# A change to a kernel

A Trainium2 kernel in raw Bass. Each change is traced through the code before it is run; then its result is given, and at the end why.

## The inputs

From the reference program:

~~~python
D_MODEL = 1024
BATCH = 1
SEQ = 2048
DEPTH = 1
DEC_BATCH = 8
DEC_SEQ = 8
PAST_LEN = 16384
PAGE_SIZE = 128
MIX_WIDTH = D_MODEL
CONV_DIM = MIX_WIDTH // 2
CONV_GROUPS = 8
CONV_W = 3
HGRN_DIM = MIX_WIDTH - CONV_DIM
HGRN_HEAD_DIM = 128
HGRN_HEADS = HGRN_DIM // HGRN_HEAD_DIM
HGRN_CHUNK = 64
IN_PROJ_DIM = 3 * CONV_DIM + 4 * HGRN_DIM
N_GROUPS = 4
EXPERTS_PER_GROUP = 8
N_EXPERTS = N_GROUPS * EXPERTS_PER_GROUP
TOP_K = 2
D_EXPERT = D_MODEL // 4
MOE_BLOCK = 128
LN_EPS = 1e-5
RMS_EPS = 1e-6
DEEPNORM_ALPHA = (2 * DEPTH) ** 0.25
DEEPNORM_BETA = (8 * DEPTH) ** -0.25
kernel_name = "hymba_conv_hgrn2_hmoe_deepnorm_step"
_drawn_inputs = setup_inputs
def setup_inputs(seed: int = 0) -> dict:
    key = jax.random.key(seed)
    ks = jax.random.split(key, 20)
    f32 = jnp.float32
    nrm = lambda k, shape, s: jax.random.normal(k, shape, f32) * s
    return {
        "x_prompt": nrm(ks[0], (BATCH, SEQ, D_MODEL), 1.0),
        "x_sample": nrm(ks[1], (DEC_BATCH, DEC_SEQ, D_MODEL), 1.0),
        "state_conv": nrm(ks[2], (DEPTH, DEC_BATCH, CONV_W - 1, CONV_DIM), 1.0),
        "state_hgrn": nrm(ks[3], (DEPTH, DEC_BATCH, HGRN_HEADS, HGRN_HEAD_DIM, HGRN_HEAD_DIM), 0.5),
        "c_prompt": nrm(ks[4], (BATCH, D_MODEL), 1.0),
        "c_sample": nrm(ks[5], (DEC_BATCH, D_MODEL), 1.0),
        "hgrn_lb_logits": nrm(ks[6], (DEPTH, HGRN_DIM), 0.5),
        "w_mod": nrm(ks[7], (DEPTH, D_MODEL, 6 * D_MODEL), 0.5 * D_MODEL ** -0.5),
        "b_mod": nrm(ks[8], (DEPTH, 6 * D_MODEL), 0.02),
        "w_in": nrm(ks[9], (DEPTH, D_MODEL, IN_PROJ_DIM), D_MODEL ** -0.5),
        "conv_w": nrm(ks[10], (DEPTH, CONV_W, CONV_DIM), CONV_W ** -0.5),
        "gnorm_w": 1.0 + nrm(ks[11], (DEPTH, HGRN_HEAD_DIM), 0.02),
        "w_out": nrm(ks[12], (DEPTH, MIX_WIDTH, D_MODEL), DEEPNORM_BETA * MIX_WIDTH ** -0.5),
        "ln_g": 1.0 + nrm(ks[13], (DEPTH, 2, D_MODEL), 0.02),
        "ln_b": nrm(ks[14], (DEPTH, 2, D_MODEL), 0.02),
        "w_router_group": nrm(ks[15], (DEPTH, D_MODEL, N_GROUPS), D_MODEL ** -0.5),
        "w_router_expert": nrm(ks[16], (DEPTH, D_MODEL, N_EXPERTS), D_MODEL ** -0.5),
        "w_e_gate": nrm(ks[17], (DEPTH, N_EXPERTS, D_MODEL, D_EXPERT), D_MODEL ** -0.5),
        "w_e_up": nrm(ks[18], (DEPTH, N_EXPERTS, D_MODEL, D_EXPERT), D_MODEL ** -0.5),
        "w_e_down": nrm(ks[19], (DEPTH, N_EXPERTS, D_EXPERT, D_MODEL), DEEPNORM_BETA * D_EXPERT ** -0.5),
    }
def setup_inputs(seed=0):
    import zlib
    import numpy as np
    out = dict(_drawn_inputs(seed))
    spreads = {}
    factors = {'state_hgrn': 6.848, 'gnorm_w': 112.337, 'state_conv': 4.267}
    for name, (base, spread) in spreads.items():
        noise = np.random.default_rng([zlib.crc32(name.encode()), seed]).standard_normal(out[name].shape)
        drawn = base * np.exp(spread * noise) if base else spread * noise
        out[name] = __import__('jax').numpy.asarray(drawn.astype(out[name].dtype))
    for name, factor in factors.items():
        out[name] = (out[name] * factor).astype(out[name].dtype)
    return out
~~~

## The kernel

This version passes the check below. Parts that the changes do not touch are left out, as marked.

~~~python
import math
from contextlib import ExitStack
import numpy as np
import concourse.bass as bass
from concourse import mybir
P = 128
D = 1024
KT = D // P
SEQ = 2048
DEC_B = 8
DEC_L = 8
NSAMP = DEC_B * DEC_L
# ... lines 13 to 27 left out
NE = 32
# ... lines 29 to 57 left out
def wait_apart(eng, sem, value, tick):
    eng.wait_ge(sem, value)
    eng.sem_inc(tick, 1)
# ... lines 61 to 72 left out
        sem = lambda name: ctx.enter_context(nc.semaphore(name))
# ... lines 74 to 283 left out
        sem = lambda name: ctx.enter_context(nc.semaphore(name))
# ... lines 285 to 1026 left out
def output_programs(nc, io, keep, scr, ctx, octx):
# ... lines 1028 to 1030 left out
    ident, neg_half, R = keep["ident"], keep["neg_half"], keep["R"]
    logits = R["logits"]
    BATCH = ((0, 4), (4, 8), (8, 12), (12, 16), (16, TILES))
    T = TILES
    LAST = T - 1
    sb = lambda name, shape, dt=F32: octx.enter_context(nc.sbuf_tensor(name, shape, dt))
    ps = lambda name, shape: octx.enter_context(nc.psum_tensor(name, shape, F32))
    sem = lambda name: ctx.enter_context(nc.semaphore(name))
# ... lines 1039 to 1060 left out
    rstd = sb("rstd", [P, 1])
# ... lines 1062 to 1075 left out
        sem(n) for n in ("prod2", "pm_read", "z_rdy", "var_rdy", "rs_rdy", "x1_rdy", "u2_rdy"))
# ... lines 1077 to 1081 left out
        sem(n) for n in ("gd_rdy", "gs_rdy", "dm_rdy", "w_rdy", "mm_rdy", "rk_rdy", "dest_rdy", "sc_out"))
# ... lines 1083 to 1087 left out
    def rows_of(t):
        return NSAMP if t == LAST else P
    def sync(sp):
# ... lines 1091 to 1130 left out
        for s in range(2):
            n_out = 16 * (LAST // 2 + (1 - s))
# ... lines 1133 to 1195 left out
    def gpsimd(pool):
# ... lines 1197 to 1199 left out
        pool.memset(logits[:, LAST, :], 0.0)
# ... lines 1201 to 1216 left out
        pool.memset(R["valid"][NSAMP:P, LAST:T], 0.0)
# ... lines 1218 to 1225 left out
        def root(t):
            n = rows_of(t)
            pool.wait_ge(var_rdy, t + 1)
            pool.tensor_tensor(rstd[0:n, :], ve[0:n, :], neg_half[0:n, 0:1], ALU.pow).then_inc(rs_rdy, 1)
# ... lines 1230 to 1242 left out
        for t in range(T):
            root(t)
            if t < LAST:
# ... lines 1246 to 1259 left out
    def tensor(pe):
# ... lines 1261 to 1307 left out
        for t in range(2, T):
# ... lines 1309 to 1315 left out
            if 3 < t < LAST:
# ... lines 1317 to 1320 left out
            for k in range(KT // 2, KT):
                if k == KT - 1 and 3 < t < LAST:
# ... lines 1323 to 1327 left out
            elif 3 < t < LAST:
                fold_halves(t - 3)
        for t in range(LAST - 3, T):
# ... lines 1331 to 1335 left out
    def vector(dve):
# ... lines 1337 to 1343 left out
        def residual(t):
# ... lines 1345 to 1347 left out
            if t == LAST:
# ... lines 1349 to 1360 left out
        def norm(t):
# ... lines 1362 to 1368 left out
            dve.scalar_tensor_tensor(x1[0:n, s, :], z[0:n, :], rstd[0:n, :], ln1[0:n, 1, :], ALU.mult, ALU.add).then_inc(x1_rdy, 1)
        def modulate_last():
            n, s, u = NSAMP, LAST % 2, u2s[LAST % UR]
            dve.wait_ge(u2_out[LAST % UR], 16 * (LAST // UR))
            dve.wait_ge(uT_ps, LAST - UR + 1)
# ... lines 1374 to 1421 left out
            dve.wait_ge(lg_sb, b)
            pick_groups(dve, R, a, b, gd_rdy)
            pick_first(dve, R, a, b)
            pick_second(dve, R, a, b, dm_rdy, mm_rdy)
            place_rows(dve, R, rk, a, b, gs_rdy, w_rdy, rk_rdy, i, dest_rdy)
    return {"sync": sync, "scalar": scalar, "gpsimd": gpsimd, "tensor": tensor, "vector": vector}
def gate_up_w(buf, s):
    return buf[:, bass.ds(s, 1), 0:KT * 2 * DE].rearrange("p a (k f) -> p (a k) f", k=KT // 2)
def load_gate_up(eng, io, keep, e, s):
    eng.dma_start(gate_up_w(keep["gu_raw"], s), io["w_e_gu"][bass.ds(e, 1)].rearrange("e k p f -> p (e k) f")).then_inc(keep["wgu_in"], 16)
def w_slot(buf, s, lo, hi):
    return buf[:, bass.ds(s, 1), lo:hi].rearrange("p a w -> p (a w)")
def split_high(act, keep, e, a, s, r):
    lo, hi = a * KT * DE, (a + 1) * KT * DE
    act.activation(w_slot(keep["gu_hi"], s, lo, hi), w_slot(keep["gu_raw"], r, lo, hi), ACT.Copy).then_inc(keep["gu_h"], 1)
def split_low(dve, keep, e, a, s, r):
    lo, hi = a * KT * DE, (a + 1) * KT * DE
    dve.wait_ge(keep["gu_h"], 2 * e + (a + 1))
    dve.tensor_tensor(w_slot(keep["gu_lo"], s, lo, hi), w_slot(keep["gu_raw"], r, lo, hi),
                      w_slot(keep["gu_hi"], s, lo, hi).bitcast(F32), ALU.subtract).then_inc(keep["gu_l"], 1)
X_GU, X_DN = 2 * KT * DE // D, DE // P
XKEPT = RAW * X_GU + (RAW - 1) * X_DN
def x1_slot(keep, t):
    i = t % XKEPT
    buf, per = (keep["gu_raw"], X_GU) if i < RAW * X_GU else (keep["dn_w"], X_DN)
    i -= 0 if i < RAW * X_GU else RAW * X_GU
    return buf[:, (NE - RAW + i // per) % RAW, (i % per) * D:(i % per + 1) * D]
def load_x1(eng, keep, scr, t, n):
    eng.dma_start(x1_slot(keep, t)[0:n, :], scr["x1"][t * P:t * P + n, :]).then_inc(keep["x1_in"][t % XKEPT], 16)
def load_down(eng, io, keep, e, s):
    eng.dma_start(keep["dn_w"][:, bass.ds(s, 1), :].rearrange("p a (k n) -> p (a k) n", k=DE // P),
                  io["w_e_down"][0, bass.ds(e, 1)].rearrange("e (k p) n -> p (e k) n", p=P)).then_inc(keep["wd_in"], 16)
def expert_phase(nc, io, keep, scr, outs, ectx, output):
    R = keep["R"]
    T = TILES
    ident, blk_tab, exp_tab = keep["ident"], keep["blk_tab"], keep["exp_tab"]
    gu_hi, gu_lo, dn_w, gu_l = keep["gu_hi"], keep["gu_lo"], keep["dn_w"], keep["gu_l"]
    wgu_in, wd_in = keep["wgu_in"], keep["wd_in"]
    KD = DE // P
    GU = 2 * DE
    WG = KT * GU
    AHEAD = 4
    RING = 8
    MAXB = 2 * TILES + NE
    with ExitStack() as ctx:
        sb = lambda name, shape, dt=F32: ectx.enter_context(nc.sbuf_tensor(name, shape, dt))
        ps = lambda name, shape: ectx.enter_context(nc.psum_tensor(name, shape, F32))
        sem = lambda name: ctx.enter_context(nc.semaphore(name))
        xg = sb("xg", [P, 2, D])
        x_hi = sb("x_hi", [P, 2, KT * P], F32R)
        x_lo = sb("x_lo", [P, 2, KT * P], F32R)
        gsig = sb("gsig", [P, DE])
        gsil = sb("gsil", [P, DE])
        hh = sb("hh", [P, DE])
        hhT = sb("hhT", [P, KD, P])
        y_sb = sb("y_sb", [P, 2, D])
        ids_ring = sb("ids_ring", [P, RING, 4], I32)
        ids_now = sb("ids_now", [P, 4], I32)
        ids_cur = sb("ids_cur", [P, 2, 4], I32)
        ecap, pidx, base = R["ecap"], R["pidx"], R["base"]
        cnt = sb("cnt", [P, NE])
        cnt_i = sb("cnt_i", [P, NE], I32)
        nb_i = sb("nb_i", [P, NE], I32)
        nb = sb("nb", [P, NE])
        cum = sb("cum", [P, 2, NE])
        cmp_, cmp2 = sb("cmp_", [P, NE]), sb("cmp2", [P, NE])
        eg, gst = sb("eg", [P, 1]), sb("gst", [P, 1])
        odd = sb("odd", [1, 1], I32)
        tab_f = sb("tab_f", [P, 2])
        rk = ps("rk_last", [P, 512])
        g2_in, ln_in = sem("g2_in"), sem("ln2_in")
        dest_rdy, sc_out = keep["dest_rdy"], keep["sc_out"]
        tab_rdy, tab_ps, tab_sb = sem("tab_rdy"), sem("tab_ps"), sem("tab_sb")
        ph = ps("ph", [P, 2, 512])
        px = ps("pxe", [P, 1024])
        pht = ps("pht", [P, 512])
        py = ps("py", [P, 1024])
        ids_in, xg_in, y_out = sem("ids_in"), sem("xg_in"), sem("y2_out")
        xT_ps, x_h, x_l = sem("xTe_ps"), sem("xe_h"), sem("xe_l")
        gu, sig, h_rdy = sem("gu_done"), sem("sig_done"), sem("h_rdy")
# ... lines 1502 to 1507 stand in the diff
        def blocks_before(eng, e):
            return eng.value_load(exp_tab[0:1, bass.ds(e, 1)], min_val=0, max_val=MAXB)
        def expert_loop(eng, split_gu, block_work):
            def expert(e, gu_next, final=False):
                first = blocks_before(eng, e)
                last = eng.snap(eng.value_load(exp_tab[0:1, bass.ds(e + 1, 1)], min_val=1, max_val=MAXB) - 1)
                with eng.If_lt(eng.to_reg(first), eng.to_reg(last)):
                    with eng.Fori(first, last) as g:
                        block_work(g, None)
                if gu_next is not None:
                    split_gu(gu_next, 0, last)
                block_work(last, gu_next, final)
            with eng.Fori(0, NE - 2) as e:
                expert(e, e + 2)
            expert(NE - 2, None)
            expert(NE - 1, None, True)
        ectx.close()
        combine = combine_programs(nc, keep, scr, outs, ctx)
        with nc.Block() as block:
            @block.sync
            def _(sp):
                def gate_up(e, s):
                    if not (isinstance(e, int) and e < RAW):
                        wait_apart(sp, gu_l, 2 * (e - RAW) + 2, tick)
                    wait_apart(sp, wgu_in, 16 * e, tick)
                    load_gate_up(sp, io, keep, e, s)
                def down(e, s):
                    if not (isinstance(e, int) and e < RAW):
                        wait_apart(sp, dn, blocks_before(sp, e - (RAW - 1)) + 1, tick)
                    wait_apart(sp, wd_in, 16 * e, tick)
                    load_down(sp, io, keep, e, s)
                output["sync"](sp)
                for e in range(RAW):
                    if e:
                        sp.wait_ge(xg_in, 16)
                        for landed in (wgu_in, wd_in):
                            sp.wait_ge(landed, 16 * e)
                    load_gate_up(sp, io, keep, e, e)
                    load_down(sp, io, keep, e, e)
                sp.dma_start(keep["ln2"][:, 0, :], row_bcast(io["ln_g"][0, 1], P)).then_inc(ln_in, 16)
                sp.dma_start(keep["ln2"][:, 1, :], row_bcast(io["ln_b"][0, 1], P)).then_inc(ln_in, 16)
                sp.dma_start(keep["gate_p"][:, :], row_bcast(scr["mod"][0, 3 * D:4 * D], P)).then_inc(g2_in, 16)
                for b in range(DEC_B):
                    sp.dma_start(keep["gate_s"][b * DEC_L:(b + 1) * DEC_L, :],
                                 row_bcast(scr["mod"][b + 1, 3 * D:4 * D], DEC_L)).then_inc(g2_in, 16)
                sp.wait_ge(g2_in, 16 * (1 + DEC_B))
                sp.wait_ge(ln_in, 32)
                sp.wait_ge(tab_sb, 1)
                sp.wait_ge(xg_in, 32)
                gate_up(3, 0)
                with sp.Fori(4, NE) as e:
                    gate_up(e, sp.snap(e % RAW))
                    down(e - 1, sp.snap((e - 1) % RAW))
                down(NE - 1, (NE - 1) % RAW)
                for t in range(RAW * X_GU):
                    sp.wait_ge(gu_l, 2 * (NE - RAW + t // X_GU) + 2)
                    load_x1(sp, keep, scr, t, P)
                for i in range(RAW - 1):
                    wait_apart(sp, dn, blocks_before(sp, NE - RAW + i + 1) + 1, tick)
                    for t in range(RAW * X_GU + i * X_DN, RAW * X_GU + (i + 1) * X_DN):
                        load_x1(sp, keep, scr, t, P)
                lead = blocks_before(sp, NE + 1)
                wait_apart(sp, y_out, 16 * lead + 32, tick)
                wait_apart(sp, ids_in, 16 * lead + 16 * (AHEAD + 1), tick)
                wait_apart(sp, xg_in, 16 * lead + 16 * AHEAD, tick)
                combine["sync"](sp)
            @block.gpsimd
            def _(pool):
                def place(buf, i):
                    return buf[:, bass.ds(i, 1), :].rearrange("p a c -> p (a c)")
                def fetch_ids(b, at_ring):
                    at = pool.value_load(blk_tab[0:1, bass.ds(P + b, 1)], min_val=0, max_val=(NE + 1) * (CAP // P) - 1)
                    pool.dma_start(place(ids_ring, at_ring), scr["list"][bass.ds(at * P, P), :]).then_inc(ids_in, 16)
                def gather(b, at_ring, half):
                    pool.tensor_copy(ids_now[:, :], place(ids_ring, at_ring)).then_inc(kept, 1)
                    wait_apart(pool, kept, b, tick)
                    pool.indirect_dma_start(xg[:, half, :], None, scr["u2"],
                                            bass.IndirectOffsetOnAxis(ap=ids_now[:, 0:1], axis=0)).then_inc(xg_in, 16)
                output["gpsimd"](pool)
                for n in range(2):
                    pool.wait_ge(keep["x1_out"][n], 16 * (T // 2 + (1 - n)))
                for n, stored in enumerate(keep["u2_out"]):
                    pool.wait_ge(stored, 16 * len(range(n, T, len(keep["u2_out"]))))
                pool.wait_ge(sc_out, 16 * 2 * T)
                pool.dma_start(ids_ring[:, 0, :], scr["list"][0:P, :]).then_inc(ids_in, 16)
# ... lines 1593 to 1598 stand in the diff
                for b in range(1, AHEAD):
                    pool.wait_ge(ids_in, 16 * b + 16)
                    fetch_ids(b + 1, b + 1)
                    pool.wait_ge(xg_in, 16 * b)
                    if b >= 2:
                        pool.wait_ge(xT_ps, b - 1)
                    gather(b, b, b % 2)
                def block(g, half):
                    prefetch(g, half)
                    store_rows(g, half)
                def prefetch(g, half):
                    ahead = g + AHEAD
                    wait_apart(pool, ids_in, 16 * ahead + 16, tick)
                    fetch_ids(ahead + 1, (ahead + 1) % RING)
# ... lines 1613 to 1623 stand in the diff
                block(1, 1)
                with pool.Fori(2, lead, 2) as g:
# ... lines 1626 to 1632 stand in the diff
                combine["gpsimd"](pool)
            @block.scalar
            def _(act):
                def split_gu(e, a, last=None):
                    if a == 0:
                        act.wait_ge(wgu_in, 16 * e + 16)
                    if last is not None:
                        act.wait_ge(gu, last + 1)
                    split_high(act, keep, e, a, act.snap(e % 2), act.snap(e % RAW))
                def x_evac(b, half):
                    act.wait_ge(xT_ps, b + 1)
                    act.activation(x_hi[:, bass.ds(half, 1), :].rearrange("p a w -> p (a w)"), px[:, :], ACT.Copy).then_inc(x_h, 1)
                def sigmoid(b, half):
                    act.wait_ge(gu, b + 1)
                    act.activation(gsig[:, :], bank(half, 0, DE), ACT.Sigmoid).then_inc(sig, 1)
                def block_work(g, gu_next, final=False):
                    now, nxt = act.snap(g % 2), act.snap((g + 1) % 2)
                    if not final:
                        act.wait_ge(hT, g + 1)
                        act.activation(hhT[:, :, :], pht[:, 0:KD * P].rearrange("p (k t) -> p k t", k=KD), ACT.Copy).then_inc(hT_sb, 1)
                        x_evac(g + 2, now)
                        sigmoid(g + 1, nxt)
                    if gu_next is not None:
                        split_gu(gu_next, 1)
                    act.wait_ge(dn, g + 2)
                    act.wait_ge(cur, g + 1)
                    act.activation(y_sb[:, bass.ds(now, 1), :].rearrange("p a d -> p (a d)"), py[:, :], ACT.Copy,
                                   scale=ids_cur[:, bass.ds(now, 1), 2:3].rearrange("p a c -> p (a c)").bitcast(F32)).then_inc(y_rdy, 1)
                output["scalar"](act)
                def split_first(e):
                    act.wait_ge(wgu_in, 16 * e + 16)
                    for a in range(2):
                        split_high(act, keep, e, a, e, e)
                split_first(0)
                act.sem_inc(y_rdy, 1)
                x_evac(0, 0)
                x_evac(1, 1)
                sigmoid(0, 0)
                split_first(1)
                act.wait_ge(tab_sb, 1)
                expert_loop(act, split_gu, block_work)
                combine["scalar"](act)
            @block.vector
            def _(dve):
                def split_gu(e, a, last=None):
                    split_low(dve, keep, e, a, dve.snap(e % 2), dve.snap(e % RAW))
                def x_evac(b, half):
                    dve.wait_ge(x_h, b + 1)
                    dve.tensor_tensor(x_lo[:, bass.ds(half, 1), :].rearrange("p a w -> p (a w)"), px[:, :],
                                      x_hi[:, bass.ds(half, 1), :].rearrange("p a w -> p (a w)").bitcast(F32), ALU.subtract).then_inc(x_l, 1)
                def gate(b, half):
                    dve.wait_ge(sig, b + 1)
                    dve.tensor_tensor(gsil[:, :], bank(half, 0, DE), gsig[:, :], ALU.mult)
                    dve.drain()
                    dve.tensor_tensor(hh[:, :], bank(half, DE, GU), gsil[:, :], ALU.mult).then_inc(h_rdy, 1)
                def block_work(g, gu_next, final=False):
                    if not final:
                        x_evac(g + 2, dve.snap(g % 2))
                        gate(g + 1, dve.snap((g + 1) % 2))
                    else:
                        dve.wait_ge(hT, g + 1)
                        dve.tensor_copy(hhT[:, :, :], pht[:, 0:KD * P].rearrange("p (k t) -> p k t", k=KD)).then_inc(hT_sb, 1)
                    if gu_next is not None:
                        split_gu(gu_next, 1)
                output["vector"](dve)
                dve.tensor_tensor(cnt[:, :], base[:, T, :], ecap[:, :], ALU.subtract)
                dve.drain()
                dve.tensor_scalar(cnt[:, :], cnt[:, :], float(P - 1), None, ALU.add)
                dve.drain()
                dve.tensor_copy(cnt_i[:, :], cnt[:, :])
                dve.drain()
                dve.tensor_scalar(nb_i[:, :], cnt_i[:, :], 7, None, ALU.logical_shift_right)
                dve.drain()
                dve.tensor_copy(nb[:, :], nb_i[:, :])
                dve.drain()
                dve.tensor_scalar(nb[:, :], nb[:, :], 1.0, None, ALU.max)
                dve.drain()
                dve.tensor_copy(cum[:, 0, :], nb[:, :])
                dve.drain()
                src = 0
                step = 1
                while step < NE:
                    dve.tensor_copy(cum[:, 1 - src, 0:step], cum[:, src, 0:step])
                    dve.tensor_tensor(cum[:, 1 - src, step:NE], cum[:, src, step:NE], cum[:, src, 0:NE - step], ALU.add)
                    dve.drain()
                    src, step = 1 - src, step * 2
                dve.tensor_scalar(cmp_[:, :], cum[:, src, :], pidx[:, :], None, ALU.is_le)
                dve.drain()
                dve.tensor_reduce(eg[:, :], cmp_[:, :], axis=AX.X, op=ALU.add)
                dve.tensor_tensor(cmp2[:, :], cmp_[:, :], nb[:, :], ALU.mult)
                dve.drain()
                dve.tensor_reduce(gst[:, :], cmp2[:, :], axis=AX.X, op=ALU.add)
                dve.tensor_scalar(tab_f[:, 0:1], eg[:, :], float(NE - 1), None, ALU.min)
                dve.drain()
                dve.tensor_tensor(gst[:, :], pidx[:, :], gst[:, :], ALU.subtract)
                dve.tensor_scalar(eg[:, :], eg[:, :], float(CAP // P), None, ALU.mult)
                dve.drain()
                dve.tensor_tensor(tab_f[:, 1:2], eg[:, :], gst[:, :], ALU.add)
                dve.drain().then_inc(tab_rdy, 1)
                dve.memset(exp_tab[:, 0:1], 0)
                dve.tensor_copy(exp_tab[:, 1:NE + 1], cum[0:1, src, :])
                dve.tensor_scalar(exp_tab[:, NE + 1:NE + 2], cum[0:1, src, NE - 1:NE], -2.0, None, ALU.add)
                dve.drain()
                dve.tensor_scalar(odd[:, :], exp_tab[:, NE:NE + 1], 1, None, ALU.bitwise_and)
                dve.drain()
                dve.tensor_tensor(exp_tab[:, NE:NE + 1], exp_tab[:, NE:NE + 1], odd[:, :], ALU.add)
                dve.tensor_tensor(exp_tab[:, NE + 1:NE + 2], exp_tab[:, NE + 1:NE + 2], odd[:, :], ALU.add)
# ... lines 1740 to 1745 stand in the diff
                x_evac(1, 1)
                gate(0, 0)
                for a in range(2):
                    split_low(dve, keep, 1, a, 1, 1)
                dve.wait_ge(tab_sb, 1)
                expert_loop(dve, split_gu, block_work)
                combine["vector"](dve)
            @block.tensor
            def _(pe):
                def expert_of(b):
                    return pe.value_load(blk_tab[0:1, bass.ds(b, 1)], min_val=0, max_val=NE - 1)
                def transposes(b, half):
                    pe.wait_ge(xg_in, 16 * b + 16)
                    if not (isinstance(b, int) and b == 0):
                        pe.wait_ge(x_l, b)
                    for k in range(KT):
                        last = pe.transpose(px[:, k * P:(k + 1) * P], xg[:, half, k * P:(k + 1) * P], ident[:, :])
                    last.then_inc(xT_ps, 1)
                def gate_up(b, e, s, half, mid):
                    pe.wait_ge(gu_l, 2 * e + 1)
                    pe.wait_ge(x_l, b + 1)
                    for k in range(KT):
                        if k == KT // 2:
                            mid()
                            pe.wait_ge(gu_l, 2 * e + 2)
                        for m, (x, w) in enumerate(((x_hi, gu_hi), (x_hi, gu_lo), (x_lo, gu_hi))):
                            last = pe.matmul(ph[:, half, :], x[:, half, k * P:(k + 1) * P], w_slot(w, s, k * GU, (k + 1) * GU),
                                             start=(k == 0 and m == 0), stop=(k == KT - 1 and m == 2))
                    last.then_inc(gu, 1)
                output["tensor"](pe)
                pe.wait_ge(dest_rdy, 5)
                pe.wait_ge(tab_rdy, 1)
                for c in range(2):
                    last = pe.matmul(rk[0:1, c * P:(c + 1) * P], tab_f[:, c:c + 1], ident[:, :], start=True, stop=True)
                last.then_inc(tab_ps, 1)
                pe.sem_inc(dn, 1)
                transposes(0, 0)
                gate_up(0, 0, 0, 0, lambda: transposes(1, 1))
                pe.wait_ge(tab_sb, 1)
                lead = blocks_before(pe, NE + 1)
                def hidden_transposes(g):
                    pe.wait_ge(h_rdy, g + 1)
                    for k in range(KD):
                        last = pe.transpose(pht[:, k * P:(k + 1) * P], hh[:, k * P:(k + 1) * P], ident[:, :])
                    last.then_inc(hT, 1)
                def down(g, s_down, e_now):
                    pe.wait_ge(hT_sb, g + 1)
                    pe.wait_ge(wd_in, 16 * e_now + 16)
                    pe.wait_ge(y_rdy, g + 1)
                    for k in range(KD):
                        for hf in range(2):
                            at = k * D + hf * 512
                            last = pe.matmul(py[:, hf * 512:(hf + 1) * 512], hhT[:, k, :], w_slot(dn_w, s_down, at, at + 512),
                                             start=(k == 0), stop=(k == KD - 1))
                    last.then_inc(dn, 1)
                def block_step(g, half):
                    e_now, e_next = expert_of(g), expert_of(g + 1)
                    s_down, s_next = pe.snap(e_now % RAW), pe.snap(e_next % 2)
                    def between():
                        hidden_transposes(g)
                        transposes(g + 2, half)
                    gate_up(g + 1, e_next, s_next, 1 - half, between)
                    down(g, s_down, e_now)
                def last_step(g):
                    e_now = expert_of(g)
                    s_down = pe.snap(e_now % RAW)
                    hidden_transposes(g)
                    down(g, s_down, e_now)
                with pe.Fori(0, lead, 2) as g:
                    block_step(g, 0)
                    block_step(pe.snap(g + 1), 1)
                block_step(lead, 0)
                last_step(pe.snap(lead + 1))
                combine["tensor"](pe)
def combine_programs(nc, keep, scr, outs, ctx):
    T = TILES
    LAST = T - 1
    R = 8
    sb = lambda name, shape, dt=F32: ctx.enter_context(nc.sbuf_tensor(name, shape, dt))
    ps = lambda name, shape: ctx.enter_context(nc.psum_tensor(name, shape, F32))
    sem = lambda name: ctx.enter_context(nc.semaphore(name))
    gate_p, gate_s, ln2, x1_in = keep["gate_p"], keep["gate_s"], keep["ln2"], keep["x1_in"]
    y2 = sb("y2_t", [P, R, 2, D])
    z = sb("z4", [P, 3, D])
    sq = sb("sq4", [P, D])
    zg = sb("zg4", [P, 2, D])
    o = sb("o_t", [P, 4, D])
    total, square = sb("total4", [P, 3]), sb("square4", [P, 3])
    ve = sb("ve4", [P, 3])
    rstd = sb("rstd4", [P, 3])
    off = sb("off4", [P, 3])
    nmean = sb("nmean4", [P, 3])
    ps_y = [ps("ps_y0", [P, D]), ps("ps_y1", [P, D])]
    ps_w = ps("ps_w4", [P, D])
    ps_n = ps("ps_n4", [P, D])
    in_ = [sem("t4_in%d" % s) for s in range(R)]
    o_out = [sem("o_out%d" % s) for s in range(4)]
    ysum, weighed, z_rdy, mean_rdy, var_rdy, off_rdy, zn_rdy, zg_rdy, o_rdy, fin_rdy = (
        sem(n + "4") for n in ("ysum", "weighed", "z_rdy", "mean_rdy", "var_rdy", "off_rdy", "zn_rdy", "zg_rdy", "o_rdy", "fin_rdy"))
    op, os_ = outs[0][0], outs[1].rearrange("b l d -> (b l) d")
    def rows_of(t):
        return NSAMP if t == LAST else P
    def sync(sp):
        def load_y(t):
            n, s = rows_of(t), t % R
            if t >= R:
                sp.wait_ge(ysum, t - R + 1)
            sp.dma_start(y2[0:n, s, :, :], scr["y2"][t * 2 * P:t * 2 * P + 2 * n, :].rearrange("(p k) d -> p k d", k=2)).then_inc(in_[s], 16)
        def store(t):
            n = rows_of(t)
            if t == LAST:
                sp.wait_ge(fin_rdy, 1)
            else:
# ... lines 1859 to 1864 stand in the diff
                load_y(t + R)
            if t + XKEPT < T:
                sp.wait_ge(z_rdy, t + 1)
                load_x1(sp, keep, scr, t + XKEPT, rows_of(t + XKEPT))
            store(t)
        for s in range(4):
            sp.wait_ge(o_out[s], 16 * len(range(s, T, 4)))
    def scalar(act):
        def spread(t):
            n, h = rows_of(t), t % 3
            act.wait_ge(z_rdy, t + 1)
            act.activation(sq[0:n, :], z[0:n, h, :], ACT.Square, bias=total[0:n, h:h + 1], scale=-float(D), accum_out=square[0:n, h:h + 1])
            act.drain().then_inc(var_rdy, 1)
        def centre(t):
            n, h = rows_of(t), t % 3
            act.wait_ge(off_rdy, t + 1)
            if t:
                act.wait_ge(zg_rdy, t)
            act.activation(ps_n[0:n, :], z[0:n, h, :], ACT.Identity, bias=off[0:n, h:h + 1], scale=rstd[0:n, h:h + 1]).then_inc(zn_rdy, 1)
        for t in range(T):
            spread(t)
            if t:
                centre(t - 1)
    def gpsimd(pool):
        def root(t):
            n, h = rows_of(t), t % 3
            pool.wait_ge(z_rdy, t + 1)
            pool.tensor_scalar(nmean[0:n, h:h + 1], total[0:n, h:h + 1], -1.0 / D, None, ALU.mult).then_inc(mean_rdy, 1)
            pool.wait_ge(var_rdy, t + 1)
            pool.tensor_scalar(ve[0:n, h:h + 1], square[0:n, h:h + 1], float(D) ** -3, LN_EPS, ALU.mult, ALU.add)
            pool.drain()
            pool.tensor_tensor(rstd[0:n, h:h + 1], ve[0:n, h:h + 1], keep["neg_half"][0:n, 0:1], ALU.pow)
            pool.drain()
            if t == LAST:
                pool.sem_inc(off_rdy, 1)
            else:
                pool.tensor_tensor(off[0:n, h:h + 1], nmean[0:n, h:h + 1], rstd[0:n, h:h + 1], ALU.mult).then_inc(off_rdy, 1)
        def shift(t):
            n = rows_of(t)
            pool.wait_ge(zg_rdy, t + 1)
            if t >= 4:
                pool.wait_ge(o_out[t % 4], 16 * (t // 4))
            pool.tensor_tensor(o[0:n, t % 4, :], zg[0:n, t % 2, :], ln2[0:n, 1, :], ALU.add).then_inc(o_rdy, 1)
        for t in range(T):
            root(t)
            if t >= 2:
                shift(t - 2)
        shift(LAST - 1)
    def tensor(pe):
        for t in range(T):
            n, s = rows_of(t), t % R
            pe.wait_ge(in_[s], 16 * (t // R) + 16)
            if t >= 2:
                pe.wait_ge(weighed, t - 1)
            for k in range(2):
                for hf in range(2):
                    last = pe.matmul(ps_y[t % 2][0:n, hf * 512:(hf + 1) * 512], keep["ident"][0:n, 0:n],
                                     y2[0:n, s, k, hf * 512:(hf + 1) * 512], start=(k == 0), stop=(k == 1))
            last.then_inc(ysum, 1)
    def vector(dve):
        def weigh(t):
            n = rows_of(t)
            dve.wait_ge(ysum, t + 1)
            dve.tensor_tensor(ps_w[0:n, :], ps_y[t % 2][0:n, :], (gate_s if n < P else gate_p)[0:n, :], ALU.mult).then_inc(weighed, 1)
        def measure(t):
            n, h = rows_of(t), t % 3
            if t >= 3:
                dve.wait_ge(zn_rdy, t - 2)
            dve.wait_ge(x1_in[t % XKEPT], 16 * (t // XKEPT) + 16)
            dve.scalar_tensor_tensor(z[0:n, h, :], x1_slot(keep, t)[0:n, :], ALPHA, ps_w[0:n, :], ALU.mult, ALU.add,
                                     accum_out=total[0:n, h:h + 1])
            dve.drain().then_inc(z_rdy, 1)
        def scale(t):
            n = rows_of(t)
            dve.wait_ge(zn_rdy, t + 1)
            if t >= 2:
                dve.wait_ge(o_rdy, t - 1)
            dve.tensor_tensor(zg[0:n, t % 2, :], ps_n[0:n, :], ln2[0:n, 0, :], ALU.mult).then_inc(zg_rdy, 1)
        def finish(t):
# ... lines 1944 to 1953 stand in the diff
            measure(t)
# ... lines 1955 to 1961 stand in the diff
    T, BT = TILES, 4
    R = {n: sb(n, [P, BT]) for n in ("gmax", "gsum", "psel", "gidx", "m1", "m2", "e1", "dm", "w1", "w2")}
    R.update({n: sb(n, [P, BT, NG]) for n in ("gd", "gs1", "gs2", "gr", "ge", "gq")})
    R.update({n: sb(n, [P, BT, NE]) for n in ("lem", "lem2", "eq1", "oh1", "oh2", "posf", "tmp", "mm")})
    R.update({
        "logits": sb("logits", [P, T, NG + NE]),
        "valid": sb("valid", [P, T]),
        "base": sb("base", [P, T + 1, NE]),
        "dest_f": sb("dest_f", [P, T, 2]),
        "dest": sb("dest", [P, T, 2], I32),
        "rows": sb("rows", [P, T, 2, 4], I32),
        "cj_g": sb("cj_g", [P, NG]),
        "cj_e": sb("cj_e", [P, NE]),
        "ecap": sb("ecap", [P, NE]),
        "pidx": sb("pidx", [P, 1]),
    })
    return R
def over_tiles(ap, a, b, n):
    return ap[:, 0:b - a].rearrange("p (t a) -> p t a", a=1).broadcast_to([P, b - a, n])
def same_tiles(ap, a, b, n):
    return ap[:, :].rearrange("p (a j) -> p a j", a=1).broadcast_to([P, b - a, n])
def pick_groups(dve, R, a, b, gd_rdy):
    t = slice(0, b - a)
    lg, le = R["logits"][:, a:b, 0:NG], R["logits"][:, a:b, NG:NG + NE]
    gd, gq, ge, tmp, lem = R["gd"][:, t, :], R["gq"][:, t, :], R["ge"][:, t, :], R["tmp"][:, t, :], R["lem"][:, t, :]
    dve.tensor_reduce(R["gmax"][:, t], lg, axis=AX.X, op=ALU.max)
    dve.drain()
    dve.tensor_tensor(gd, lg, over_tiles(R["gmax"], a, b, NG), ALU.subtract)
    dve.drain().then_inc(gd_rdy, 1)
    dve.tensor_scalar(gq, gd, 0.0, None, ALU.is_equal)
    dve.drain()
    dve.tensor_tensor(ge, gq, same_tiles(R["cj_g"], a, b, NG), ALU.mult)
    dve.tensor_copy(tmp, le)
    dve.drain()
    dve.tensor_reduce(R["gidx"][:, t], ge, axis=AX.X, op=ALU.min)
    dve.drain()
    dve.tensor_tensor(gq, same_tiles(R["cj_g"], a, b, NG), over_tiles(R["gidx"], a, b, NG), ALU.is_equal)
    dve.drain()
    dve.tensor_scalar(gq, gq, -1.0, BIG, ALU.add, ALU.mult)
    dve.drain()
    pen = gq.rearrange("p t (g a) -> p (t g) a", a=1).broadcast_to([P, (b - a) * NG, EPG])
    dve.tensor_tensor(lem.rearrange("p t (g e) -> p (t g) e", e=EPG), tmp.rearrange("p t (g e) -> p (t g) e", e=EPG), pen, ALU.add)
    dve.drain()
def pick_top(dve, R, a, b, src, val, onehot):
    t = slice(0, b - a)
    eq1, tmp = R["eq1"][:, t, :], R["tmp"][:, t, :]
    dve.tensor_reduce(R[val][:, t], R[src][:, t, :], axis=AX.X, op=ALU.max)
    dve.drain()
    dve.tensor_tensor(eq1, R[src][:, t, :], over_tiles(R[val], a, b, NE), ALU.is_equal)
    dve.drain()
    dve.tensor_tensor(tmp, eq1, same_tiles(R["cj_e"], a, b, NE), ALU.mult)
    dve.drain()
    dve.tensor_reduce(R["e1"][:, t], tmp, axis=AX.X, op=ALU.min)
    dve.drain()
    dve.tensor_tensor(R[onehot][:, t, :], same_tiles(R["cj_e"], a, b, NE), over_tiles(R["e1"], a, b, NE), ALU.is_equal)
    dve.drain()
def pick_first(dve, R, a, b):
    t = slice(0, b - a)
    pick_top(dve, R, a, b, "lem", "m1", "oh1")
    dve.scalar_tensor_tensor(R["lem2"][:, t, :], R["oh1"][:, t, :], -BIG, R["lem"][:, t, :], ALU.mult, ALU.add)
    dve.drain()
def pick_second(dve, R, a, b, dm_rdy, mm_rdy):
    t = slice(0, b - a)
    pick_top(dve, R, a, b, "lem2", "m2", "oh2")
    dve.tensor_tensor(R["dm"][:, t], R["m1"][:, t], R["m2"][:, t], ALU.subtract)
    dve.tensor_tensor(R["tmp"][:, t, :], R["oh1"][:, t, :], R["oh2"][:, t, :], ALU.add)
    dve.drain().then_inc(dm_rdy, 1)
    dve.tensor_tensor(R["mm"][:, t, :], R["tmp"][:, t, :],
                      R["valid"][:, a:b].rearrange("p (t a) -> p t a", a=1).broadcast_to([P, b - a, NE]), ALU.mult)
    dve.drain().then_inc(mm_rdy, 1)
def count_rows(pe, keep, rk, a, b, rk_rdy):
    n = (b - a) * NE
    mf = keep["R"]["mm"][:, 0:b - a, :].rearrange("p t e -> p (t e)")
    pe.matmul(rk[:, 0:n], keep["tri"][:, :], mf, start=True, stop=True)
    pe.matmul(rk[:, 256:256 + n], keep["ones"][:, :], mf, start=True, stop=True).then_inc(rk_rdy, 1)
def group_shares(act, R, a, b, gs_rdy):
    t = slice(0, b - a)
    act.activation(R["gs1"][:, t, :], R["gd"][:, t, :], ACT.Sigmoid)
    act.activation(R["gs2"][:, t, :], R["gd"][:, t, :], ACT.Sigmoid, scale=-1.0).then_inc(gs_rdy, 1)
def pair_shares(act, R, a, b, w_rdy):
# ... lines 2042 to 2078 left out
def build(nc, io, outs):
# ... lines 2080 to 2087 left out
    with ExitStack() as ctx:
# ... lines 2089 to 2129 left out
            "R": routing_tiles(sb),
# ... lines 2131 to 2134 left out
        keep.update({"gate_p": sb("gate_p", [P, D]), "gate_s": sb("gate_s", [NSAMP, D]), "ln2": sb("ln2", [P, 2, D]),
                     "gu_raw": sb("w_gu_raw", [P, RAW, 2 * KT * DE]), "dn_w": sb("w_dn_w", [P, RAW, DE // P * D])})
        keep["x1_in"] = [ctx.enter_context(nc.semaphore("x1_in%d" % i)) for i in range(XKEPT)]
# ... lines 2138 to 2172 left out
~~~

## The check

Each version is built for the chip and then run in the instruction-level simulator with its race detector on. The run must end, and the outputs must be finite and agree with the reference within bounds. A version can fail by a data race, a semaphore race, a deadlock, NaN or inf, wrong values, a read of memory that it has not written, or a refusal by the build. The simulator fills memory that was never written with NaN and refuses most reads of bytes that still belong to an earlier tile.

## Change 1, to the kernel above

~~~diff
--- before.py
+++ after.py
@@ -1502,6 +1502,7 @@
         hT, hT_sb = sem("hT_ps"), sem("hT_sb")
         dn, y_rdy, cur = sem("dn_done"), sem("y_rdy"), sem("cur_rdy")
         kept = sem("kept")
+        first_gather = sem("first_gather")
         tick = keep["tick"]
         def bank(half, lo, hi):
             return ph[:, bass.ds(half, 1), lo:hi].rearrange("p a f -> p (a f)")
@@ -1593,6 +1594,7 @@
                 pool.wait_ge(ids_in, 16)
                 pool.indirect_dma_start(xg[:, 0, :], None, scr["u2"],
                                         bass.IndirectOffsetOnAxis(ap=ids_ring[:, 0, 0:1], axis=0)).then_inc(xg_in, 16)
+                pool.sem_inc(first_gather, 1)
                 pool.wait_ge(tab_sb, 1)
                 lead = blocks_before(pool, NE + 1)
                 fetch_ids(1, 1)
@@ -1613,11 +1615,11 @@
                     wait_apart(pool, xg_in, 16 * ahead, tick)
                     wait_apart(pool, xT_ps, ahead - 1, tick)
                     gather(ahead, ahead % RING, half)
-                def store_rows(g, half):
+                def store_rows(g, half, last=False):
                     pool.tensor_copy(ids_cur[:, half, :], place(ids_ring, g % RING)).then_inc(cur, 1)
                     wait_apart(pool, cur, g + 1, tick)
                     wait_apart(pool, y_rdy, g + 2, tick)
-                    if not (isinstance(g, int) and g == 0):
+                    if not last and not (isinstance(g, int) and g == 0):
                         wait_apart(pool, y_out, 16 * g, tick)
                     pool.indirect_dma_start(scr["y2"], bass.IndirectOffsetOnAxis(ap=ids_cur[:, half, 1:2], axis=0), y_sb[:, half, :], None).then_inc(y_out, 16)
                 block(0, 0)
@@ -1626,7 +1628,7 @@
                     block(g, 0)
                     block(pool.snap(g + 1), 1)
                 store_rows(lead, 0)
-                store_rows(pool.snap(lead + 1), 1)
+                store_rows(pool.snap(lead + 1), 1, True)
                 wait_apart(pool, y_out, 16 * lead + 32, tick)
                 wait_apart(pool, ids_in, 16 * lead + 16 * (AHEAD + 1), tick)
                 wait_apart(pool, xg_in, 16 * lead + 16 * AHEAD, tick)
@@ -1740,6 +1742,7 @@
                 dve.wait_ge(tab_ps, 1)
                 dve.tensor_copy(blk_tab[:, :], rk[0:1, 0:2 * P])
                 dve.drain().then_inc(tab_sb, 1)
+                dve.wait_ge(first_gather, 1)
                 for a in range(2):
                     split_low(dve, keep, 0, a, 0, 0)
                 x_evac(0, 0)
@@ -1859,6 +1862,8 @@
                 sp.wait_ge(o_rdy, t + 1)
             sp.dma_start(os_ if n < P else op[t * P:t * P + n, :], o[0:n, t % 4, :]).then_inc(o_out[t % 4], 16)
         for t in range(R):
+            if t >= 2:
+                sp.wait_ge(in_[t - 2], 16)
             load_y(t)
         for t in range(T):
             if t + R < T:
@@ -1944,10 +1949,10 @@
             n, h = rows_of(t), t % 3
             dve.wait_ge(o_out[t % 4], 16 * (t // 4))
             dve.wait_ge(mean_rdy, t + 1)
-            dve.scalar_tensor_tensor(zg[0:n, t % 2, :], z[0:n, h, :], nmean[0:n, h:h + 1], ln2[0:n, 0, :], ALU.add, ALU.mult)
+            dve.scalar_tensor_tensor(o[0:n, t % 4, :], z[0:n, h, :], nmean[0:n, h:h + 1], ln2[0:n, 0, :], ALU.add, ALU.mult)
             dve.wait_ge(off_rdy, t + 1)
             dve.drain()
-            dve.scalar_tensor_tensor(o[0:n, t % 4, :], zg[0:n, t % 2, :], rstd[0:n, h:h + 1], ln2[0:n, 1, :], ALU.mult, ALU.add).then_inc(fin_rdy, 1)
+            dve.scalar_tensor_tensor(o[0:n, t % 4, :], o[0:n, t % 4, :], rstd[0:n, h:h + 1], ln2[0:n, 1, :], ALU.mult, ALU.add).then_inc(fin_rdy, 1)
         for t in range(T):
             weigh(t)
             dve.drain()
@@ -1955,7 +1960,6 @@
             if t >= 2:
                 scale(t - 2)
         scale(LAST - 1)
-        dve.wait_ge(o_rdy, LAST - 1)
         finish(LAST)
     return {"sync": sync, "scalar": scalar, "gpsimd": gpsimd, "tensor": tensor, "vector": vector}
 def routing_tiles(sb):
~~~

### Trace

1. The hunks in order.
 - A new semaphore, `first_gather`.
 - Pool increments it right after issuing the first gather into `xg[:, 0, :]`.
 - `store_rows` gains `last`, which skips the wait on `y_out`.
 - The call for `lead + 1` passes `True`; it touches `y_sb`, `ids_cur` and `scr["y2"]`.
 - Vector waits for `first_gather` before splitting expert 0.
 - The first eight `load_y` calls are throttled by `in_[t - 2]`.
 - `finish` uses `o` instead of `zg` for its intermediate.
 - The wait `dve.wait_ge(o_rdy, LAST - 1)` goes.

2. `first_gather`: can the wait block for ever? Pool reaches `pool.sem_inc(first_gather, 1)` after `output["gpsimd"]` and its waits on `x1_out`, `u2_out`, `sc_out` and `ids_in`. Vector has finished issuing `output["vector"]` by then, and issues the table work before its new wait. Its table needs `tab_ps` from TensorE, which waits for `dest_rdy` 5 and `tab_rdy` 1, neither dependent on Pool's new point. Pool waits for `tab_sb` only after its increment, and vector increments `tab_sb` before its new wait. Neither engine holds what the other needs, so there is no cycle from these lines.

3. Does something between them need the delayed splits? Sync's early loads wait for `xg_in` 16, `wgu_in` and `wd_in`, all DMA completions. Scalar's `split_first(0)` needs `wgu_in` 16. TensorE's `gate_up(0, ...)` waits for `gu_l` 1, which now comes later, but nothing before Pool's increment waits for that. One increment, one wait at 1: the value can be met in one way only. The increment means only that the gather was issued, and vector reads no `xg` on its strength; the data wait remains `xg_in` in `transposes`. The total of semaphores lies in left-out lines, so it cannot be counted against the limit.

4. `store_rows` counts. Let lead = 46 as an example. Blocks 0 to 47 each scatter once, giving 48 * 16 = 768. The final waits on Pool and sync ask for `16 * lead + 32` = 768, so all scatters must have landed in full. The trip g = 2 still waits for 32, g = 46 still waits for 736. Only g = 47 omits its wait for 752. Thus scatters 46 and 47 may be in flight together on one semaphore.
 The Trainium skill's DMA page warns that two DMAs sharing a semaphore let an intermediate value be met by a mixture. After the last scatter the only waits are at the grand total, where no mixture can substitute. No wait for 752 remains anywhere in the printed code. This closes the semaphore question.

5. Is a source buffer reused too soon? Block 47 uses half 1, last used by block 45. Before scatter 46 is issued, Pool waits for `y_out` 736, which covers scatters 0 to 45. The copy into `ids_cur[:, 1, :]` for 47 comes after that. ScalarE writes `y_sb` half 1 for 47 only after `act.wait_ge(cur, g + 1)` = 48, and that increment rides on the same copy. Scatter 46 reads half 0, disjoint. `y_rdy` is waited at 49: one seed plus 48 activations, which agrees. The older reader of `ids_cur` half 1 is the block 45 activation, covered by Pool's earlier wait for `y_rdy` 47.

6. Do scatters 46 and 47 name the same rows of `scr["y2"]`? Real token entries carry distinct destination rows, since combine reads two rows per token as `(p k)`. Padding entries are the concern: an expert's final block is rarely full, and an odd total adds a whole padding block, reached through `eg` = 32 times `CAP // P`. What destination a padding entry holds is set in left-out lines, as is the size of `y2`. If padding in both blocks names one spare row, two unordered writes meet there; the skill's DMA page says issue on one queue does not order writes. Combine reads only rows below 2 * 2112 = 4224, so a clash on spare rows would not alter a value, but could be reported as a data race. The printed lines do not establish that clash. This remains the open risk.

7. Who reads `scr["y2"]` afterwards? Sync's `load_y` runs inside `combine["sync"]`, after its own `wait_apart(sp, y_out, 16 * lead + 32, tick)`. Both last scatters are therefore complete before the first load.

8. The load throttle. For t = 2, sync waits for `in_[0]` 16, set by load 0; for t = 7, for `in_[5]` 16, set by load 5. Each load was issued before its wait and needs no consumer. Second loads into the same slots are issued by sync only after it has passed these waits, so 16 is met by the first load alone. t = 0 and 1 have no wait. Slots and in-loop waits on `ysum` are unchanged.

9. `finish(16)`: T = 17, h = 1, slot 16 % 4 = 0, 64 partitions. `dve.wait_ge(o_out[t % 4], 16 * (t // 4))` asks for 64. Stores 0, 4, 8 and 12 use slot 0 and give exactly 64, each held behind the one before by `shift`. Thus shift 12 and its store are finished before vector first writes `o[0:64, 0, :]`. Pool's later shifts, 13 to 15, use slots 1, 2, 3. The early write has the same wait in front of it as the late one.

10. Was the removed `o_rdy` wait protecting more? It asked for 15, meaning shifts 0 to 14 had finished reading `zg`; it guarded slot 0, last read by shift 14. `finish` no longer writes `zg`, so the wait has no access left to guard. `scale(15)` writes `zg` slot 1 under its own wait for `o_rdy` 14, which covers shift 13.

11. Is the new in-place operation sound? The first instruction writes `o` from `z`, `nmean` and `ln2`; `dve.drain()` stands before the second, which reads `o` at the same elements it writes. A same-engine read after write needs more than issue order, and the explicit drain supplies it. Shapes are [64, 1024] throughout, fp32 in SBUF, all starting at partition 0. `rstd` is ordered by `off_rdy` 17 after Pool's drain, `nmean` by `mean_rdy` 17. The arithmetic is unchanged. Store 16 waits for `fin_rdy` 1, carried by the second instruction. Could store 12 depend on vector's last step? It needs `o_rdy` 13 from shift 12, whose `zg` was scaled long before, so no cycle arises.

12. Weighing. No certain fault appears. The riskiest new access is scatter `lead + 1` into `scr["y2"]` beside scatter `lead`: its source is closed by the earlier `y_out` wait at `16 * lead`, its readers by the final `16 * lead + 32`. Its destination rows are disjoint for real tokens, while padding rows depend on unseen lines. The forecast is a pass, with a data race on padding rows as the main alternative.

Verdict before the run: it passes the check (chance of passing: 66 in 100).

### Result

The version failed with a data race.

~~~text
RaceCondition: Single-core race (core 0)
WRITE(y2_scratch) without proper synchronization with prior op WRITE(y2_scratch) that updates y2_out to 784, but this WRITE only waited on y2_out >= 768 since its last clear or decrement (16 increments before that are not counted). Both are SDMA packets (numbered per (queue, engine) ring, over the whole run, in the order their producers registered them): prior is packet #189 on SWDGE queue 0 (qPoolDynamic) engine 8; current is packet #190 on SWDGE queue 0 (qPoolDynamic) engine 8: same ring (engine 8), but no packet from #189 up to (not including) #190 carries DMB or WB, and a bit on the later  [cut]
Prior Instruction I-10881 :  PL DMACopy out=[dt.float32@y2_scratch_set:[[1024, 4352], [1, 1024]]] in=[dt.float32@y_sb_set:[[2048, 128], [1, 1024]], dt.int32@ids_cur_set+1:[[8, 128], [1, 1]], R[Pool_last_index_10879]] queue=qPoolDynamic mode=Copy oob_is_err=True cce_op=AluOpType.bypass single_packet=False ant_dge_precooked=False  update:S[y2_out]+=16
Current Instruction I-10899 :  PL DMACopy out=[dt.float32@y2_scratch_set:[[1024, 4352], [1, 1024]]] in=[dt.float32@y_sb_set+1024:[[2048, 128], [1, 1024]], dt.int32@ids_cur_set+5:[[8, 128], [1, 1]], R[Pool_last_index_10897]] queue=qPoolDynamic mode=Copy oob_is_err=True cce_op=AluOpType.bypass single_packet=False ant_dge_precooked=False  update:S[y2_out]+=16
~~~

## Trying a fix

Step 6 names it: I-10881, scatter `lead`, raises `y2_out` to 784; I-10899, scatter `lead + 1`, waited only for 768, so `lead` is 48. The `not last` test drops the wait for 784 between these writes. The message is cut after "a bit on the later".

~~~diff
--- before.py
+++ after.py
@@ -1620,5 +1620,5 @@
                     wait_apart(pool, cur, g + 1, tick)
                     wait_apart(pool, y_rdy, g + 2, tick)
-                    if not last and not (isinstance(g, int) and g == 0):
+                    if not (isinstance(g, int) and g == 0):
                         wait_apart(pool, y_out, 16 * g, tick)
                     pool.indirect_dma_start(scr["y2"], bass.IndirectOffsetOnAxis(ap=ids_cur[:, half, 1:2], axis=0), y_sb[:, half, :], None).then_inc(y_out, 16)
~~~

With `lead` 48 the last scatter again waits for `16 * g` = 784, so scatter 48 has landed in full before it is issued. No semaphore or buffer is added; `last` stays as an unused argument. The run stopped before most of the combine phase, so its throttled loads and the in-place `finish` are still untried. Their counts, 16 on `in_` and 64 on `o_out`, hold by steps 8 to 11, so a pass is likely. Chance of passing: 92 in 100.

The patched version passed the check.

The pass confirms that restoring the wait removes the race, and that nothing behind it fails the check; the patched version was not run on a chip. The patch cures the fault. It gives up the overlap of the last two scatters, so that part of the change is gone, and leaves `last` and the `True` at its call without effect. The other hunks passed together; none was tested alone.

## Why change 1 failed

By the Trainium skill's DMA page, a later write is not ordered after an earlier one even on the same engine and queue; the full completion count orders them. Before the change, `wait_apart(pool, y_out, 16 * g, tick)` supplied that count in front of every scatter but the first. The later `16 * lead + 32` orders readers, not the two writes.

Chip harm is unclear. The message prints the whole destination, not the rows hit, and padding destinations are not printed. Combine reads only rows below 4224, so a clash confined to spare rows would change no output (not run).

The trace in hindsight. Step 6 met the place and rightly left it open; the weighing in step 12 went wrong. It named the race as the main alternative, yet let the disjoint rows of real tokens carry a pass. For that, the padding rows had to be disjoint too, or a clash there had to go unreported, and the printed lines establish neither.

Step 4 had already established that the two could be in flight together, then closed only the semaphore question; step 7 closed the readers. Step 4's counts are right for its example of lead = 46; the run had 48. The patched version keeps the `first_gather` wait, the `in_` throttle and the in-place `finish`, and passes with them, in line with steps 2, 8, 9 and 11.

To carry over. When a change drops the completion wait between two DMAs that may write the same bytes, check write against write as well as the readers: a later wait for the grand total does not order the two. For an indirect scatter the rows depend on its indices, and the detector's message here shows the whole tensor as each one's destination.
